# A change to a kernel

A Trainium2 kernel in raw Bass. Each change is traced through the code before it is run; then its result is given, and at the end why.

## The inputs

From the reference program:

~~~python
D_MODEL = 1024
BATCH = 1
SEQ = 256
DEPTH = 2
MEM_LEN = 256
XA_HEADS = 4
XA_HEAD_DIM = D_MODEL // XA_HEADS
D_FF = 256 * ((8 * D_MODEL // 3 + 255) // 256)
BRANCH_W = D_MODEL // 2
S5_GROUP = 16
S5_GROUPS = BRANCH_W // S5_GROUP
S5_STATE = 64
LRU_HEADS = 8
LRU_HEAD_DIM = BRANCH_W // LRU_HEADS
LRU_CONV = 4
LRU_C = 8.0
RW_HEAD_DIM = 64
RW_HEADS = BRANCH_W // RW_HEAD_DIM
RW_DECAY_RANK = 64
RW_A_RANK = 64
RW_GATE_RANK = 128
RW_COLS = 3 * BRANCH_W + RW_DECAY_RANK + RW_A_RANK + RW_GATE_RANK
N_BRANCH = 3
IN_COLS = BRANCH_W + 2 * BRANCH_W + RW_COLS + N_BRANCH * D_MODEL
IN_SPLITS = [BRANCH_W, 2 * BRANCH_W, 3 * BRANCH_W, 3 * BRANCH_W + RW_COLS]
RW_SPLITS = [BRANCH_W, 2 * BRANCH_W, 3 * BRANCH_W, 3 * BRANCH_W + RW_DECAY_RANK,
             3 * BRANCH_W + RW_DECAY_RANK + RW_A_RANK]
ALPHA = (2 * DEPTH) ** 0.25
BETA = (8 * DEPTH) ** -0.25
LN_EPS = 1e-5
RW_GN_EPS = 64e-5
kernel_name = "hybrid_s5_rglru_rwkv7_deepnorm_trunk"
~~~

The reference program's inputs, by name, type and shape:

~~~text
x: float32 [1, 256, 1024]
mem: float32 [1, 256, 1024]
ffn1_wg: float32 [2, 1024, 2816]
ffn1_wu: float32 [2, 1024, 2816]
ffn1_wd: float32 [2, 2816, 1024]
ln1_g: float32 [2, 1024]
ln1_b: float32 [2, 1024]
w_in: float32 [2, 1024, 6400]
s5_lam_re: float32 [2, 32, 64]
s5_lam_im: float32 [2, 32, 64]
s5_log_dt: float32 [2, 32]
s5_b_re: float32 [2, 32, 64, 16]
s5_b_im: float32 [2, 32, 64, 16]
s5_c_re: float32 [2, 32, 16, 64]
s5_c_im: float32 [2, 32, 16, 64]
s5_d: float32 [2, 512]
s5_glu_w1: float32 [2, 512, 1024]
s5_glu_w2: float32 [2, 512, 1024]
lru_conv_w: float32 [2, 4, 512]
lru_conv_b: float32 [2, 512]
lru_wa: float32 [2, 8, 64, 64]
lru_ba: float32 [2, 512]
lru_wx: float32 [2, 8, 64, 64]
lru_bx: float32 [2, 512]
lru_lambda: float32 [2, 512]
lru_w_out: float32 [2, 512, 1024]
rw_mu: float32 [2, 1792]
rw_w0: float32 [2, 512]
rw_w_up: float32 [2, 64, 512]
rw_a0: float32 [2, 512]
rw_a_up: float32 [2, 64, 512]
rw_g_up: float32 [2, 128, 512]
rw_k_k: float32 [2, 512]
rw_k_a: float32 [2, 512]
rw_r_k: float32 [2, 8, 64]
rw_ln_g: float32 [2, 512]
rw_ln_b: float32 [2, 512]
rw_w_out: float32 [2, 512, 1024]
mix_w_out: float32 [2, 1024, 1024]
ln2_g: float32 [2, 1024]
ln2_b: float32 [2, 1024]
xa_wq: float32 [2, 1024, 1024]
xa_wkv: float32 [2, 1024, 2048]
xa_wo: float32 [2, 1024, 1024]
ln3_g: float32 [2, 1024]
ln3_b: float32 [2, 1024]
ffn2_wg: float32 [2, 1024, 2816]
ffn2_wu: float32 [2, 1024, 2816]
ffn2_wd: float32 [2, 2816, 1024]
ln4_g: float32 [2, 1024]
ln4_b: float32 [2, 1024]
~~~

## The kernel

This version passes the check below. Parts that the changes do not touch are left out, as marked.

~~~python
from contextlib import ExitStack
import concourse.bass as bass
import numpy as np
from concourse import mybir
ALU = mybir.AluOpType
ACT = mybir.ActivationFunctionType
AX = mybir.AxisListType
F32 = mybir.dt.float32
F32R = mybir.dt.float32r
P = 128
D = 1024
T = 256
M = 256
L = 2
# ... lines 15 to 18 left out
NW = W // P
NT = T // P
H = T // 2
NS = 16
C = 64
# ... lines 24 to 29 left out
ALPHA = (2 * L) ** 0.25
# ... lines 31 to 36 left out
EDEC = float(np.exp(-0.5))
# ... lines 38 to 51 left out
    at, where = start, {}
# ... lines 53 to 93 left out
def plan():
    zs = [("z", j) for j in (0, 1, 6, 7, 8, 9, 10, 11, 12, 2, 3, 4, 5)]
    mid = [("gate", j) for j in range(4)] + [("w1", 0), ("w2", 0), ("w1", 1), ("w2", 1)]
# ... lines 97 to 103 stand in the diff
            "lru": 2, "rw": 2, "k": 1, "v": 1, "q": 1, "attn": 1}
NOT_WEIGHTS = ("attn", "rowsT", "cT", "bT", "k0", "s5o", "memT")
PLAN = plan()
FFN_KINDS = "gud"
PIECES = [(kind, j, m) for kind, j in PLAN if kind not in NOT_WEIGHTS for m in range(2)]
INDEX = {x: n for n, x in enumerate(PIECES)}
PLAIN = ("w1", "w2", "lru", "rw")
POOL_LO = [("g0", 0, 0), ("g1", 0, 0), ("z", 0, 0)]
# ... lines 112 to 121 left out
ZORD = [x[1] for x in PLAN if x[0] == "z"]
def trunk(nc, io, consts, out):
    with ExitStack() as ctx:
# ... lines 125 to 135 left out
        def sem(name, n=None):
            s = nc.alloc_semaphore(name)
            per_layer[s.name] = n
            return s
        def at(s, n):
            return s, layer[0] * per_layer[s.name] + n
# ... lines 142 to 176 left out
        def pc(name, k=0, n=1):
            a = (PCOL_A if name in PCOL_A else PCOL_B)[name][0]
            return pcol[:, a + k:a + k + n]
        xtok = view(xtok_t, 0, NT, D)
# ... lines 181 to 217 left out
        yT = view(reg_z, 1024, NW, T)
# ... lines 219 to 222 left out
        sw, ra = view(work, 1024, NW, T), view(work, 4096, NW, T)
        dec, rk, eN, eC = (view(reg_r, 1024 * i, NW, T) for i in range(4))
        eP = view(work, 5120, NW, T)
        lora_in = view(work, 9216, 2, T)
        xc = h_ = view(work, 4096, NW, T)
        a_, th_, gi_ = (view(work, 6144 + 1024 * i, NW, T) for i in range(3))
# ... lines 229 to 231 left out
        S0 = [view(reg_a, 5376 + 256 * i, NW, C) for i in range(2)]
        lnbc = view(work, 0, 2, D)
# ... lines 234 to 267 left out
        kkn = small_cols("kkn", 2 * NT * NW)
        nmax, rsum, rinv = (small_cols(n, 2 * XH) for n in ("nmax", "rsum", "rinv"))
        assert used[0] <= 512
        banks = [ctx.enter_context(nc.psum_tensor(f"bank{b}", [P, 512], F32)) for b in range(4)]
        upper = ctx.enter_context(nc.psum_tensor("banks4to7", [P, 2048], F32))
        banks += [upper[:, 512 * b:512 * b + 512] for b in range(4)]
        def bank(b, *dims):
            names = "abcd"[:len(dims)]
            if len(dims) <= 1:
                return banks[b][:, :]
            return banks[b][:, :].rearrange(f"p ({' '.join(names)}) -> p {' '.join(names)}",
                                            **{x: d for x, d in zip(names[1:], dims[1:])})
        def rota(kind, j, b=0):
# ... lines 281 to 292 left out
        s_piece = sem("piece_multiplied", len(PIECES))
# ... lines 294 to 304 left out
        s_lnw = sem("ln_weights_loaded", 128)
# ... lines 306 to 317 left out
        s_lnxa = sem("ln_normalised_act", 8)
# ... lines 319 to 325 stand in the diff
        s_bcT = sem("bc_turned", 6)
# ... lines 327 to 339 left out
        s_lg = sem("lru_gates_product", 2)
# ... lines 341 to 346 stand in the diff
        s_lora_in = sem("rwkv_lora_input", 2)
# ... lines 348 to 351 left out
        s_ss = sem("rwkv_kk_sums", 1)
        s_nrm = sem("rwkv_kk_sums_read", 1)
# ... lines 354 to 356 left out
        s_dec = sem("rwkv_decay_sums", 1)
        s_exp = sem("rwkv_exponentials", 3)
        s_rk = sem("rwkv_rk", 1)
        s_rks = sem("rwkv_rk_scaled", 4)
# ... lines 361 to 386 left out
        s_y = sem("rwkv_y", 4)
        s_ye = sem("rwkv_y_evac", 8)
# ... lines 389 to 471 left out
        def number(kind, j, m, l=None):
# ... lines 473 to 481 left out
        def split_index(kind, j, m=1, ahead=0, l=None, further=True):
# ... lines 483 to 488 left out
        def done_chunk(eng, kind, j):
            eng.wait_ge(*at(s_piece, INDEX[(kind, j, 1)] + 1))
# ... lines 491 to 493 left out
            def mark(self, ins, s):
                ins.then_inc(s, 1)
                self.n[s.name] = self.n.get(s.name, 0) + 1
                return self.n[s.name]
            def then(self, ins, s=None):
                s = s or self.chain
                self.eng.wait_ge(s, self.mark(ins, s))
        block = ctx.enter_context(nc.Block())
        @block.sync
        def _(sp):
            sp.dma_start(cst[:, 0:P], consts[:, 0:P]).then_inc(s_pre, 16)
            for t in range(NT):
                sp.dma_start(xtok[:, t, :], io["x"][0, t * P:(t + 1) * P, :]).then_inc(s_prex[t], 16)
# ... lines 507 to 543 left out
            def piece(l, n):
                kind, j, m = PIECES[n]
                n += l * len(PIECES)
                if n >= RAW:
                    sp.wait_ge(s_piece, n - RAW + 1)
# ... lines 549 to 567 left out
            for t in range(NT):
                sp.wait_ge(s_last[t], 1)
                sp.dma_start(out[0, t * P:(t + 1) * P, :], xtok[:, t, :]).then_inc(s_out, 16)
            sp.wait_ge(s_out, 16 * NT)
        @block.tensor
        def _(pe):
            mm = nc.tensor.matmul
# ... lines 575 to 592 left out
            def half_chunk(kind, j, m, src, ready=None):
# ... lines 594 to 611 left out
                last.then_inc(s_piece, 1)
            def first_chunk(kind, j, n):
# ... lines 614 to 628 left out
                for m in range(2):
# ... lines 630 to 639 left out
                    last.then_inc(s_piece, 1)
# ... lines 641 to 643 left out
            def token_piece(kind, j, m, src, first):
# ... lines 645 to 649 left out
                last.then_inc(s_piece, 1)
# ... lines 651 to 655 left out
            def token_last(kind, j, src):
                ws = [take(kind, j, m) for m in range(2)]
                for t in range(NT):
                    for h in range(2):
                        for m, w in enumerate(ws):
                            last = mm3(banks[4 + 2 * t + h][:, :], [x[:, held(kind, j) + m, t * P:(t + 1) * P] for x in src],
                                       [x[:, 0, 512 * h:512 * (h + 1)] for x in w], False, m == 1)
                            if t == 1 and h == 1:
                                last.then_inc(s_piece, 1)
# ... lines 665 to 690 left out
            def ln_turn(n, between=None):
# ... lines 692 to 698 left out
                last.then_inc(s_lnT, 1)
# ... lines 700 to 702 left out
                for b in (2, 3, 0, 1):
# ... lines 704 to 706 left out
                    turn(1, 2 * b + 1).then_inc(s_lnT, 1)
# ... lines 708 to 732 left out
            for l in range(L):
# ... lines 734 to 738 left out
                def z_chunk():
                    if len(zq) == len(ZORD):
                        first_chunk("z", zq.pop(0), 0)
                    else:
                        by_channel("z", zq.pop(0), xT)
# ... lines 744 to 758 left out
                def s5_out(t):
# ... lines 760 to 770 left out
                    for q in range(4):
                        r = slice(32 * q, 32 * q + 32)
                        mm(o[r, 0, :], k0T[r, t, :], zu2[r, t, :, 0], start=True, stop=False, skip_group_check=True)
# ... lines 774 to 781 left out
                z_chunk()
                s5_k0()
# ... lines 784 to 794 stand in the diff
                while zq:
                    if len(zq) == 1:
                        pe.wait_ge(*at(s_fwd, 8))
                        pe.wait_ge(*at(s_lora_in, 2))
                        for t in range(NW):
                            last = mm(bank(4 + t // 2, 2, T)[:, t % 2, :], ups[0:C, t * P:(t + 1) * P],
                                      lora_in[0:C, 0, :], start=True, stop=True)
                        last.then_inc(s_lora, 1)
                        for t in range(NW):
                            last = mm(bank(6 + t // 2, 2, T)[:, t % 2, :], ups[C:P, t * P:(t + 1) * P],
# ... lines 805 to 816 left out
                last.then_inc(s_ss, 1)
# ... lines 818 to 832 left out
                pe.wait_ge(*at(s_rks, NW))
# ... lines 834 to 863 left out
                for g in range(4):
                    if g == 0:
                        pe.wait_ge(*at(s_lga, 8))
# ... lines 867 to 965 left out
                        solve_V(1)
# ... lines 967 to 974 stand in the diff
                        r = slice(C * par, C * par + C)
                        last = mm(banks[4 + par][r, t * C:(t + 1) * C], G[:, 2 * q + par, 0:C], SV[:, c, h, :],
                                  start=(t == 0), stop=(c == 0), skip_group_check=True)
                    if c >= 1:
                        pe.wait_ge(*at(s_S, c))
                        for h in range(8):
                            t, par = h // 2, h % 2
                            r = slice(C * par, C * par + C)
                            last = mm(banks[4 + par][r, t * C:(t + 1) * C], AR[r, t, c, 0, :], S0[c % 2][r, t, :],
# ... lines 984 to 987 left out
                    for h in range(8):
                        t, par = h // 2, h % 2
                        r = slice(C * par, C * par + C)
                        last = mm(banks[6 + par][0:C, 256 + t * C:256 + (t + 1) * C], X_[r, t * NC + c, :],
# ... lines 992 to 995 left out
                    if c < NC - 1:
                        for h in range(8):
                            t, par = h // 2, h % 2
                            r = slice(C * par, C * par + C)
# ... lines 1000 to 1005 stand in the diff
                        r = slice(C * par, C * par + C)
                        o = banks[4 + par][r, 256 + t * C:256 + (t + 1) * C]
                        last = mm(o, SV[:, c, h, :], G[:, 2 * q + par, C:P], start=(t == 0), stop=(c == 0),
                                  skip_group_check=True)
                    if c >= 1:
                        for h in range(8):
                            t, par = h // 2, h % 2
                            r = slice(C * par, C * par + C)
                            last = mm(banks[4 + par][r, 256 + t * C:256 + (t + 1) * C], S0[c % 2][r, t, :],
                                      AR[r, t, c, 1, :], start=False, stop=True, skip_group_check=True)
                    last.then_inc(s_y, 1)
                pe.wait_ge(*at(s_ye, 2 * NC))
                for h in range(2):
                    last = mm(banks[4 + h][:, :], const("heads"), yT[:, 2 * h:2 * h + 2, :], start=True, stop=True)
# ... lines 1020 to 1028 left out
                def memory_values(j):
                    o = claim("v", j)
                    for m in range(2):
# ... lines 1032 to 1038 left out
                        last.then_inc(s_piece, 1)
# ... lines 1040 to 1114 left out
        def _(act):
            st = Steps(act, c_act)
            def f(o, i, func, **kw):
                return nc.scalar.activation(o, i, func, **kw)
            hi_at = [0]
            def hi_to(kind, j, m=1, ahead=0, l=None, further=True):
                while hi_at[0] <= split_index(kind, j, m, ahead, l, further):
                    i = hi_at[0]
                    if i >= SPLIT:
                        act.wait_ge(s_piece, SPLITS[i - SPLIT] + 1)
                    loaded(act, SPLITS[i])
                    st.mark(f(hi_flat(i), raw_flat(SPLITS[i]), ACT.Copy), s_hi)
                    hi_at[0] += 1
# ... lines 1128 to 1131 left out
            def ln(n):
                def affine(o, b):
                    for d in (2 * b, 2 * b + 1):
                        ins = f(o[:, d, :], bank(4 + b, 2, T)[:, d % 2, :], ACT.Identity, scale=pc(f"ln{n}_g", d),
                                bias=pc(f"ln{n}_b", d))
                    return ins
                for b in range(2):
                    act.wait_ge(*at(s_lnT, 5 * n + 4 + b))
                    st.mark(affine(xT[0], b), s_xha)
                for b in range(2):
                    st.mark(affine(xf, b), s_xTa)
# ... lines 1143 to 1162 left out
            for b in range(2):
                act.wait_ge(s_preT, 3 + b)
                f(xT[0][:, 2 * b:2 * b + 2, :], bank(4 + b, 2, T), ACT.Copy).then_inc(s_preA, 1)
            for l in range(L):
# ... lines 1167 to 1180 left out
                def prep_evac(kind, bs):
                    for b in bs:
# ... lines 1183 to 1186 left out
                        else:
                            ins = f(view(cT, 512 * b, 512), o, ACT.Copy, scale=-1.0 if b else 1.0)
                            if b == 0:
                                ins = f(cN[0].rearrange("p t c -> p (t c)"), o, ACT.Copy, scale=-1.0)
                        st.mark(ins, s_bce)
                steps = {2: [prep1], 4: [prep2, prep3], 5: [lambda: rotation(0, "u0", 5, 0)],
                         7: [lambda: rotation(1, "u0", 7, 0)], 9: [lambda: prep_evac("cT", (0, 1))]}
                for j in range(NF // 2):
                    if j in steps:
                        hi_to("g0", j)
                    for g in steps.get(j, ()):
                        g()
                    silu(0, j)
# ... lines 1200 to 1207 stand in the diff
                            .then_inc(s_lnw, 16)
                ln_weights(0)
                hi_to("z", ZORD[0], 0, further=False)
                normalise(0, 0)
                prep_evac("bT", (0, 1))
                hi_to("z", ZORD[0], further=False)
                normalise(0, 1)
                ln(0)
# ... lines 1216 to 1236 left out
                for g in range(2):
                    act.wait_ge(*at(s_lora, g + 1))
                    for t in range(NW):
                        st.mark(f((sw, ra)[g][:, t, :], bank(4 + 2 * g + t // 2, 2, T)[:, t % 2, :], ACT.Sigmoid,
                                  bias=pc("a0" if g else "w0", t)), s_lora_a)
                def gate_evac(j):
                    done_chunk(act, "gate", j)
                    if j >= 4:
                        act.wait_ge(*at(s_m, j - 3))
                    st.mark(f(gates[:, 2 * (j % 4):2 * (j % 4) + 2, :], bank(rota("gate", j), 2, T), ACT.Sigmoid),
                            s_gact)
# ... lines 1248 to 1275 stand in the diff
                act.wait_ge(*at(s_tok, 1))
                for b in range(2):
                    st.mark(f(BKtok[:, 4 * b:4 * b + 4, :], bank(4 + b, 4, P), ACT.Copy), s_toke)
                act.wait_ge(*at(s_tok, 2))
# ... lines 1280 to 1286 stand in the diff
                        st.mark(f((a_, gi_)[g][:, t, :], bank(4 + 2 * g + t // 2, 2, T)[:, t % 2, :], ACT.Sigmoid,
                                  bias=pc("bx" if g else "ba", t)), s_lga)
                act.wait_ge(*at(s_lga, 4))
                for t in range(NW):
                    st.mark(f(th_[:, t, :], a_[:, t, :], ACT.Tanh, scale=sp8[:, t:t + 1]), s_lth)
# ... lines 1292 to 1297 stand in the diff
                hi_to("gate", 5, 0)
                gate_evac(4)
                for i in range(5):
# ... lines 1301 to 1304 left out
                    if i == 4:
                        act.wait_ge(*at(s_V, 17))
                        st.mark(f(X_[:, 1::2, :], bank(7, 8, C), ACT.Copy), s_Va)
# ... lines 1308 to 1318 left out
                for c in range(NC):
                    hi_to("gate", 8 + c)
                    act.wait_ge(*at(s_Sa, c + 1))
                    for par in range(2):
                        ins = f(SV[0:C, c, par::2, :], bank(6 + par, 2, NW, C)[0:C, 1], ACT.Copy)
                    st.mark(ins, s_Sae)
                    hi_to("gate", 8 + c, ahead=1)
                    gate_evac(8 + c)
                    if c == 0:
                        done_chunk(act, "lru", 1)
                        act.dma_start(memtok, io["mem"][0].rearrange("(t p) d -> p t d", p=P)).then_inc(s_memld, 16)
                    act.wait_ge(*at(s_y, c + 1))
                    for par in range(2):
                        r = slice(C * par, C * par + C)
                        st.mark(f(yT[r, :, C * c:C * c + C], bank(4 + par, 2, NW, C)[r, 1], ACT.Copy), s_ye)
                hi_to("k", 0)
                for b in range(4):
                    act.wait_ge(*at(s_memT, b + 1))
                    st.mark(f(memT[0][:, 2 * b:2 * b + 2, :], bank(rota("memT", 0, b), 2, M), ACT.Copy), s_memTe)
                def k_evac(j):
                    done_chunk(act, "k", j)
                    st.mark(f(kmT[:, 2 * j:2 * j + 2, :], bank(rota("k", j), 2, M), ACT.Copy), s_kv)
                def v_evac(j):
                    done_chunk(act, "v", j)
                    st.mark(f(vm[:, :, 256 * j:256 * j + 256], bank(rota("v", j), 2, 256), ACT.Copy), s_kv)
                def merged_hi(j):
                    act.wait_ge(*at(s_m, 8 + j + 1))
                    st.mark(f(merged_r[0][:, 2 * j:2 * j + 2, :], merged[:, 2 * j:2 * j + 2, :], ACT.Copy), s_mh)
# ... lines 1347 to 1365 left out
                merged_hi(3)
# ... lines 1367 to 1380 stand in the diff
                    act.wait_ge(*at(s_mx, h + 1))
                    for t in range(NT):
                        k = NT * h + t
                        ins = f(attn_p[:, h, t, :], banks[rota("attn", h)][:, t * M:(t + 1) * M], ACT.Exp, bias=nmax[:, k:k + 1],
                                scale=1.0 / 16.0, accum_out=rsum[:, k:k + 1])
                    st.mark(ins, s_ex2)
                def q_evac(j):
                    done_chunk(act, "q", j)
                    st.mark(f(qT[:, 2 * j:2 * j + 2, :], bank(rota("q", j), 2, T), ACT.Copy), s_q)
# ... lines 1390 to 1441 left out
        def _(dve):
            st = Steps(dve, c_dve)
            v = nc.vector
            tt, ts, stt = v.tensor_tensor, v.tensor_scalar, v.scalar_tensor_tensor
            lo_at = [0]
            def lo_to(kind, j, m=1, ahead=0, l=None, further=True):
                while lo_at[0] <= split_index(kind, j, m, ahead, l, further):
                    i = lo_at[0]
                    if LO_AT[SPLITS[i]][0] == "dve":
                        dve.wait_ge(s_hi, i + 1)
# ... lines 1452 to 1460 stand in the diff
                            dve.wait_ge(*at(s_acc, 3 * n + 2 * t + h + 1))
                        else:
                            done_chunk(dve, kind, j)
                        x = xtok[:, t, 512 * h:512 * h + 512]
                        ins = stt(x, banks[4 + 2 * t + h][:, :], scale, x, ALU.mult, ALU.add)
                        if h == 1:
                            st.then(ins, s_lny)
                        else:
                            st.then(ins)
# ... lines 1470 to 1475 stand in the diff
                if n == 3 and layer[0] == L - 1:
                    st.then(ts(xtok[:, 1, :], xtok[:, 1, :], mv[1][:, 0:1], rstd[1], ALU.subtract, ALU.mult))
                    return
                x = xtok[:, 1, 512:D]
                st.mark(ts(x, x, mv[1][:, 0:1], rstd[1], ALU.subtract, ALU.mult), s_lnx)
                def affine(o, b):
                    for d in (2 * b, 2 * b + 1):
                        ins = ts(o[:, d, :], bank(4 + b, 2, T)[:, d % 2, :], pc(f"ln{n}_g", d), pc(f"ln{n}_b", d),
                                 ALU.mult, ALU.add)
                    return ins
                for piece in between:
                    lo_to(*piece, further=False)
                for b in range(2, 4):
                    dve.wait_ge(*at(s_lnT, 5 * n + b))
                    st.mark(affine(xT[0], b), s_xhd)
                for piece in after:
                    lo_to(*piece, further=False)
                for b in range(2, 4):
                    sl = slice(2 * b, 2 * b + 2)
                    st.then(affine(xf, b))
                    st.mark(tt(xT[1][:, sl, :], xf[:, sl, :], xT[0][:, sl, :], ALU.subtract), s_xTd)
# ... lines 1497 to 1520 left out
            def prep_a():
                lre, lim, lam = pc("lam_re", 0, NS), pc("lam_im", 0, NS), pc("lam", 0, NW)
# ... lines 1523 to 1547 left out
            def prep_b():
                lre, lim = pc("lam_re", 0, NS), pc("lam_im", 0, NS)
# ... lines 1550 to 1552 left out
                st.then(ts(t2, t1, -2.0, 1.0, ALU.mult, ALU.add))
# ... lines 1554 to 1556 left out
                lo_to("u0", 5)
                st.then(tt(nim, rho, t1, ALU.mult))
                st.then(ts(lbr, nre, 1.0, None, ALU.add))
                st.then(tt(rho2, rho, rho, ALU.mult))
                st.then(tt(t1, lre, lre, ALU.mult))
# ... lines 1562 to 1568 stand in the diff
                st.then(tt(fr, t1, den, ALU.mult))
                st.then(tt(t1, nim, lre, ALU.mult))
                st.then(tt(t2, nre, lim, ALU.mult))
# ... lines 1572 to 1598 left out
            for l in range(L):
                layer[0] = l
                for j in range(NF // 2):
                    lo_to("g0", j, 0)
# ... lines 1603 to 1608 left out
                    if j in (5, 7):
                        rotation_combine((j - 5) // 2, ("g0", j), ("u0", j, 0))
# ... lines 1611 to 1616 stand in the diff
                    sl = slice(4 * t + b, 4 * t + b + 3, 2)
                    cs, sn = (x[:, sl, :].unsqueeze(2).to_broadcast([P, 2, 2, H]) for x in (cosT, sinT))
# ... lines 1619 to 1633 left out
                    lo_to(*piece)
# ... lines 1635 to 1639 left out
                def s5_skip(t):
                    dve.wait_ge(*at(s_y5, t + 1))
# ... lines 1642 to 1649 stand in the diff
                        s5_half(t, b, ("z", ZORD[2 + 2 * t + b]))
                def shift(a, n):
                    before = shifted[:, 0:n, :]
                    st.then(tt(before, zrw[:, a:a + n, 0:T], zrw[:, a:a + n, 1:T + 1], ALU.subtract))
                    for t in range(n):
                        ins = stt(zrw[:, a + t, 1:T + 1], before[:, t, :], pc("mu", a + t), zrw[:, a + t, 1:T + 1],
                                  ALU.mult, ALU.add)
                        st.then(ins, s_shift)
                def convolve(t):
                    st.then(ts(xc[:, t, :], lx[:, t, 0:T], pc("conv_w", t), pc("conv_b", t), ALU.mult, ALU.add))
# ... lines 1660 to 1675 left out
                for t in range(NW):
                    ins = ts(kk[:, t, :], zrw[:, 4 + t, 1:T + 1], pc("k_k", t), None, ALU.mult)
                st.then(ins, s_kk)
                lo_to("z", ZORD[12], 0)
                shift(0, 4)
                lo_to("z", ZORD[12])
                lo_to("gate", 0, 0, further=False)
                shift(8, 4)
                lo_to("gate", 0, further=False)
                s5_skip(NW - 1)
                r_, k_, v_ = (zrw[:, a:a + 4, 1:T + 1] for a in (0, 4, 8))
                dve.wait_ge(*at(s_lora_a, 4))
# ... lines 1688 to 1711 stand in the diff
                dve.wait_ge(*at(s_y5d, NW))
                for t in range(NW):
                    tt(BK[:, t, :, 0, :], ra[:, t, :].rearrange("p (c s) -> p c s", c=NC),
                       eN[:, t, :].rearrange("p (c s) -> p c s", c=NC), ALU.mult)
                    tt(BK[:, t, :, 1, :], k_[:, t, :].rearrange("p (c s) -> p c s", c=NC),
                       eN[:, t, :].rearrange("p (c s) -> p c s", c=NC), ALU.mult)
                dve.wait_ge(*at(s_exp, 2))
                for t in range(NW):
# ... lines 1720 to 1726 stand in the diff
                             eC[:, t, :].rearrange("p (c s) -> p c s", c=NC), ALU.mult)
                st.then(v.tensor_copy(pC, split(eC)[:, :, :, C - 1]), s_ops)
                lo_to("gate", 3, further=False)
# ... lines 1730 to 1736 left out
                def merge(k):
                    j, b = (k % 4) // 2, k % 2
                    sl = slice(2 * (k % 4), 2 * (k % 4) + 2)
                    tmp = (glu if k < 4 else mtmp)[:, 2 * b:2 * b + 2, :]
                    if k < 4:
                        dve.wait_ge(*at(s_gact, k + 1))
                        dve.wait_ge(*at(s_glu, k + 1))
                        done_chunk(dve, "w1", j)
                        st.then(tt(tmp, tmp, bank(rota("w1", j, b), 2, T), ALU.mult))
                        st.then(tt(merged[:, sl, :], tmp, gates[:, sl, :], ALU.mult), s_m)
                        return
                    kind = "lru" if k < 8 else "rw"
                    dve.wait_ge(*at(s_gact, k + 1))
                    done_chunk(dve, kind, j)
                    st.then(tt(tmp, gates[:, sl, :], bank(rota(kind, j, b), 2, T), ALU.mult))
                    st.then(tt(merged[:, sl, :], merged[:, sl, :], tmp, ALU.add), s_m)
# ... lines 1753 to 1760 left out
                merge(0)
                merge(1)
                G4 = G.rearrange("p (q h) s -> p q h s", h=2)
                def masked_G(g):
                    dve.wait_ge(*at(s_G, g + 1))
# ... lines 1766 to 1775 stand in the diff
                masked_G(3)
                def lru(t):
                    st.then(v.tensor_tensor_scan(h_[:, t, :], a_[:, t, :], gi_[:, t, :], 0.0, ALU.mult, ALU.add))
# ... lines 1779 to 1784 left out
                dve.wait_ge(*at(s_N, 1))
# ... lines 1786 to 1797 stand in the diff
                dve.wait_ge(*at(s_Nb, 6))
# ... lines 1799 to 1805 stand in the diff
                for i in range(5):
# ... lines 1807 to 1810 left out
                    if i < 3:
                        lo_to("gate", 5 + i, further=False)
# ... lines 1813 to 1815 left out
                    if i == 4:
                        dve.wait_ge(*at(s_V, 18))
                        st.mark(v.tensor_copy(X_[:, 0::2, :], bank(6, 8, C)), s_Vd)
                        for k in range(4, 8):
                            merge(k)
                        break
                    dve.wait_ge(*at(s_W, 2 * i + 2))
# ... lines 1823 to 1832 stand in the diff
                    dve.wait_ge(*at(s_U, c + 1))
# ... lines 1834 to 1836 left out
                    lo_to("gate", 8 + c, further=False)
                    if c < NC - 1:
                        dve.wait_ge(*at(s_Sn, c + 1))
                        pcb = pC[:, :, c:c + 1].to_broadcast([P, NW, C])
                        src, new = bank(7, 2, NW, C)[:, 0], S0[(c + 1) % 2]
                        if c:
                            st.then(tt(new, src, S0[c % 2], ALU.add))
# ... lines 1844 to 1876 left out
                merge(8)
                merge(9)
# ... lines 1879 to 1881 left out
                merge(10)
                merge(11)
                lo_to("mix", 0, 0)
                merged_lo(2)
# ... lines 1886 to 1892 stand in the diff
                    k = slice(NT * h, NT * h + NT)
                    st.then(v.tensor_reduce(nmax[:, k], bank(rota("attn", h), NT, M), AX.X, ALU.max))
                    st.then(ts(nmax[:, k], nmax[:, k], -1.0 / 16.0, None, ALU.mult), s_mx)
                def normalise(h):
# ... lines 1897 to 1899 left out
                    for t in range(NT):
                        ins = ts(attn_p[:, h, t, :], attn_p[:, h, t, :], rinv[:, NT * h + t:NT * h + t + 1], None,
# ... lines 1902 to 1934 left out
            dve.wait_ge(*at(s_lnw, 32 * 4))
            st.then(tt(xtok[:, 1, :], xtok[:, 1, :], lnbc[:, 0, :], ALU.mult))
            tt(xtok[:, 1, :], xtok[:, 1, :], lnbc[:, 1, :], ALU.add).then_inc(s_last[1], 1)
        @block.gpsimd
        def _(pool):
# ... lines 1940 to 1944 left out
            def ln(n, first=None):
                final = n == 3 and layer[0] == L - 1
                if first:
                    piece_lo(*first)
                for t in range(NT):
                    pool.wait_ge(*at(s_lnv, NT * n + t + 1))
                    st.then(tt(rstd[t], vare[t], NEG_HALF, ALU.pow), s_lnr)
                    st.mark(g.tensor_scalar(nbias[t], mv[t][:, 0:1], rstd[t], -1.0, ALU.mult, ALU.mult), s_lnb)
                pool.wait_ge(*at(s_lnw, 32 * (n + 1)))
                if final:
                    pool.wait_ge(*at(s_lnxa, NT * n + 1))
                    st.then(tt(xtok[:, 0, :], xtok[:, 0, :], lnbc[:, 0, :], ALU.mult))
                    tt(xtok[:, 0, :], xtok[:, 0, :], lnbc[:, 1, :], ALU.add).then_inc(s_last[0], 1)
                    return
                for b in range(2):
                    pool.wait_ge(*at(s_xTa, 2 * n + b + 1))
                    sl = slice(2 * b, 2 * b + 2)
# ... lines 1962 to 1968 stand in the diff
                n = number(kind, j, m, l)
# ... lines 1970 to 1977 left out
            piece_lo("g0", 0, 0, 0)
            for l in range(L):
# ... lines 1980 to 1983 left out
                g.tensor_copy(prow[r0:r0 + NS, 0, :].rearrange("s (g q) -> s g q", g=2),
                              dt_raw[r0:r0 + NS, :].unsqueeze(2).to_broadcast([NS, 2, 64])).then_inc(s_dtx, 1)
# ... lines 1986 to 2026 left out
                pool.wait_ge(*at(s_nrm, 1))
# ... lines 2028 to 2057 left out
~~~

## The check

Each version is built for the chip and then run in the instruction-level simulator with its race detector on. The run must end, and the outputs must be finite and agree with the reference within bounds. A version can fail by a data race, a semaphore race, a deadlock, NaN or inf, wrong values, a read of memory that it has not written, or a refusal by the build. The simulator fills memory that was never written with NaN and refuses most reads of bytes that still belong to an earlier tile.

## Change 1, to the kernel above

~~~diff
--- before.py
+++ after.py
@@ -97,7 +97,7 @@
     mid += [("gate", j) for j in range(4, 8)] + [("lru", 0), ("lru", 1)] + [("gate", j) for j in range(8, 12)]
     mid += [("memT", 0)] + [("k", j) for j in range(4)] + [("v", 0), ("rw", 0), ("rw", 1), ("v", 1)]
     mid += [("mix", j) for j in range(4)] + [("v", 2), ("v", 3)]
-    zs = [zs[0], ("k0", 0)] + zs[1:5] + [("s5o", 0)] + zs[5:7] + [("s5o", 1)] + zs[7:9] + [("s5o", 2)] + zs[9:] + [("s5o", 3)]
+    zs = [zs[0], ("k0", 0)] + zs[1:6] + [("s5o", 0)] + zs[6:8] + [("s5o", 1)] + zs[8:10] + [("s5o", 2)] + zs[10:] + [("s5o", 3)]
     out = ffn_items(0) + [("bT", 0)] + zs + mid + [("q", j) for j in range(4)] + [("attn", h) for h in range(XH)]
     return out + [("wo", j) for j in range(4)] + ffn_items(1)
 BANKS_OF = {"rowsT": 1, "memT": 4, "cT": 2, "bT": 4, "k0": 1, "s5o": 1, "g0": 1, "u0": 1, "g1": 1, "u1": 1, "z": 1, "gate": 1, "w1": 2, "w2": 2,
@@ -319,7 +319,8 @@
         s_lnT = sem("ln_turned", 20)
         s_xTa = sem("xT_from_act", 8)
         s_xTd = sem("xT_from_dve", 8)
-        s_xg = sem("x_tok_gain_applied", 16)
+        s_xg = sem("x_tok_gain_applied", 14)
+        s_xgd = sem("x_tok_scaled_by_dve", 2)
         s_p1 = sem("prep_dve", 4)
         s_p2 = sem("prep_act", 6)
         s_p3 = sem("prep_pool", 6)
@@ -341,6 +342,7 @@
         s_lga = sem("lru_gates_act", 12)
         s_lth = sem("lru_tanh", 4)
         s_lq = sem("lru_square", 1)
+        s_gx = sem("lru_input_gated", 1)
         s_lm = sem("lru_multiplier", 1)
         s_yl = sem("lru_y", 4)
         s_shift = sem("rwkv_shifted", 14)
@@ -784,11 +786,12 @@
                 z_chunk()
                 s5_in(0)
                 for step in (("in", 1), None, ("out", 0), ("in", 2), None, ("out", 1), ("in", 3), None, ("out", 2), None):
-                    if step is None or step[0] == "in" and step[1] == 1:
+                    if step is None or step == ("in", 1):
+                        z_chunk()
                         z_chunk()
                     if step is None:
-                        z_chunk()
-                    elif step[0] == "in":
+                        continue
+                    if step[0] == "in":
                         s5_in(step[1])
                     else:
                         s5_out(step[1])
@@ -967,8 +970,6 @@
                 pe.wait_ge(*at(s_Va, 9))
                 pe.wait_ge(*at(s_Vd, 9))
                 for c in range(NC):
-                    if c >= 1:
-                        pe.wait_ge(*at(s_ye, 2 * c))
                     for h in range(8):
                         t, par = h // 2, h % 2
                         q = t * NC + c
@@ -1000,6 +1001,8 @@
                             last = mm(banks[7][r, t * C:(t + 1) * C], BKtok[:, t * NC + c, C * par:C * par + C],
                                       SV[:, c, h, :], start=True, stop=True)
                         last.then_inc(s_Sn, 1)
+                    if c >= 1:
+                        pe.wait_ge(*at(s_ye, 2 * c))
                     for h in range(8):
                         t, par = h // 2, h % 2
                         q = t * NC + c
@@ -1200,8 +1203,9 @@
                     hidden_hi(0, j)
                 def ln_weights(n):
                     if n or layer[0]:
-                        act.wait_ge(*at(s_xg, 2 * NT * n))
+                        act.wait_ge(*at(s_xg, max(4 * n - 2, 0)))
                     if n == 1:
+                        act.wait_ge(*at(s_xgd, 2))
                         act.wait_ge(*at(s_yrw, 1))
                     for k, x in enumerate("gb"):
                         act.dma_start(lnbc[:, k, :], io[f"ln{n + 1}_{x}"][l].unsqueeze(0).to_broadcast([P, D]))\
@@ -1248,28 +1252,26 @@
                 hi_to("gate", 1, 0)
                 gate_evac(0)
                 hi_to("gate", 2, 0)
-                gate_evac(1)
+                act.wait_ge(*at(s_rk, 1))
+                for t in range(NW):
+                    st.mark(f(rk[:, t, :], rk[:, t, :], ACT.Copy, scale=pc("r_k", t)), s_rks)
+                act.wait_ge(*at(s_dec, 1))
+                st.mark(f(eN, dec, ACT.Exp, scale=EDEC), s_exp)
+                st.mark(f(eP, sw, ACT.Exp, scale=-EDEC), s_exp)
+                st.mark(f(eC, dec, ACT.Exp, scale=-EDEC), s_exp)
                 act.wait_ge(*at(s_lora, 3))
                 for h in range(2):
                     st.mark(f(gRW[:, 2 * h:2 * h + 2, :], bank(6 + h, 2, T), ACT.Copy), s_lora_a)
                 hi_to("gate", 2)
-                act.wait_ge(*at(s_dec, 1))
-                st.mark(f(eN, dec, ACT.Exp, scale=EDEC), s_exp)
-                st.mark(f(eP, sw, ACT.Exp, scale=-EDEC), s_exp)
-                st.mark(f(eC, dec, ACT.Exp, scale=-EDEC), s_exp)
                 hi_to("gate", 3, 0)
-                act.wait_ge(*at(s_rk, 1))
-                for t in range(NW):
-                    st.mark(f(rk[:, t, :], rk[:, t, :], ACT.Copy, scale=pc("r_k", t)), s_rks)
-                hi_to("gate", 3)
                 for t in range(NW):
                     act.wait_ge(*at(s_y5d, t + 1))
                     st.mark(f(zu[:, t, :], zu[:, t, :], ACT.Gelu_apprx_tanh), s_ys5)
-                gate_evac(2)
-                gate_evac(3)
+                for j in range(1, 4):
+                    gate_evac(j)
                 def glu_sigmoid(j):
-                    done_chunk(act, "w2", j)
                     for b in range(2):
+                        act.wait_ge(*at(s_piece, INDEX[("w2", j, b)] + 1))
                         if j:
                             act.wait_ge(*at(s_m, b + 1))
                         st.mark(f(glu[:, 2 * b:2 * b + 2, :], bank(rota("w2", j, b), 2, T), ACT.Sigmoid), s_glu)
@@ -1280,7 +1282,7 @@
                 for b in range(2):
                     st.mark(f(SV[C:P, :, 2 * b:2 * b + 2, :], bank(4 + b, 4, 2, C)[C:P], ACT.Copy), s_toke)
                 glu_sigmoid(0)
-                hi_to("gate", 4, 0)
+                hi_to("gate", 4, 0, further=False)
                 for g in range(2):
                     act.wait_ge(*at(s_lg, g + 1))
                     for t in range(NW):
@@ -1292,6 +1294,7 @@
                 act.wait_ge(*at(s_lth, 4))
                 for t in range(NW):
                     st.mark(f(a_[:, t, :], a_[:, t, :], ACT.Exp, scale=sp8n[:, t:t + 1]), s_lga)
+                hi_to("gate", 4)
                 act.wait_ge(*at(s_lq, 1))
                 st.mark(f(th_, th_, ACT.Sqrt), s_lm)
                 glu_sigmoid(1)
@@ -1367,14 +1370,14 @@
                 hi_to("mix", 0)
                 v_evac(1)
                 hi_to("v", 2, 0, further=False)
+                hi_to("v", 2, 1, further=False)
+                hi_to("v", 3, 0, further=False)
                 normalise(1, 0)
-                hi_to("v", 2, 1, further=False)
+                hi_to("v", 3, 1, further=False)
                 normalise(1, 1)
-                hi_to("v", 3, 0, further=False)
                 v_evac(2)
-                hi_to("v", 3, 1, further=False)
+                hi_to("q", 0, 0, further=False)
                 ln(1)
-                hi_to("q", 0, 0)
                 v_evac(3)
                 hi_to("q", 0)
                 def softmax_exp(h):
@@ -1452,9 +1455,9 @@
                         n = SPLITS[i]
                         st.mark(tt(lo_flat(n), raw_flat(n), hi_flat(i), ALU.subtract), s_lo["dve"])
                     lo_at[0] += 1
-            def ln(n, kind, j, scale, after, within=(), between=()):
+            def ln(n, kind, j, scale, after, within=(), between=(), halfway=()):
                 if n or layer[0]:
-                    dve.wait_ge(*at(s_xg, 2 * NT * n))
+                    dve.wait_ge(*at(s_xg, max(4 * n - 2, 0)))
                 for t in range(NT):
                     for h in range(2):
                         if t == 0 or h == 0:
@@ -1470,6 +1473,9 @@
                         st.then(v.bn_stats(stats[t][:, 6 * h:6 * h + 6], x))
                     st.then(v.bn_aggr(mv[t], stats[t]))
                     st.mark(ts(vare[t], mv[t][:, 1:2], LNE, None, ALU.add), s_lnv)
+                    if t == 0:
+                        for piece in halfway:
+                            lo_to(*piece, further=False)
                 for piece in within:
                     lo_to(*piece, further=False)
                 dve.wait_ge(*at(s_lnr, NT * n + NT))
@@ -1562,7 +1568,8 @@
                 st.then(tt(t2, lim, lim, ALU.mult))
                 st.then(tt(den, t1, t2, ALU.add))
                 st.then(v.reciprocal(den, den))
-                lo_to("u0", 5, 1, 1)
+            def prep_c():
+                lre, lim = pc("lam_re", 0, NS), pc("lam_im", 0, NS)
                 st.then(tt(t1, nre, lre, ALU.mult))
                 st.then(tt(t2, nim, lim, ALU.mult))
                 st.then(tt(t1, t1, t2, ALU.add))
@@ -1611,6 +1618,9 @@
                     if j == 5:
                         prep_b()
                     hidden(0, j)
+                    if j == 5:
+                        lo_to("g0", 6, 0)
+                        prep_c()
                 lo_to("d0", NF // 2 - 1, further=False)
                 ln(0, "d0", NF // 2 - 1, 0.5 / ALPHA, [("z", ZORD[0])])
                 def s5_half(t, b, piece):
@@ -1642,8 +1652,13 @@
                     u = zu2[:, t].rearrange("p k j -> p j k")
                     y = banks[rota("s5o", t)][:, 0:T].rearrange("p (j k) -> p j k", j=2)
                     st.then(stt(u, u, pc("s5_d", t), y, ALU.mult, ALU.add), s_y5d)
+                lo_to("z", ZORD[1], further=False)
+                dve.wait_ge(*at(s_lnw, 32))
+                dve.wait_ge(*at(s_lnT, 5))
+                st.then(tt(xtok[:, 1, :], xtok[:, 1, :], lnbc[:, 0, :], ALU.mult), s_xgd)
+                st.then(tt(xtok[:, 1, :], xtok[:, 1, :], lnbc[:, 1, :], ALU.add), s_xgd)
                 lo_to("z", ZORD[1])
-                dve.wait_ge(*at(s_xg, 2 * NT))
+                dve.wait_ge(*at(s_xg, 2))
                 for t in range(NW):
                     for b in range(2):
                         lo_to("z", ZORD[2 + 2 * t + b], 0)
@@ -1688,24 +1703,25 @@
                 for t in range(NW):
                     ins = v.tensor_tensor_scan(dec[:, t, :], const("reset"), sw[:, t, :], 0.0, ALU.mult, ALU.add)
                 st.then(ins)
+                lo_to("gate", 1, 0, further=False)
                 st.then(tt(sw, dec, sw, ALU.subtract), s_dec)
-                lo_to("gate", 1, 0, further=False)
                 dve.wait_ge(*at(s_lora_a, 8))
                 for t in range(NW):
                     ins = ts(rk[:, t, :], ra[:, t, :], pc("k_a", t), omka[:, t:t + 1], ALU.mult, ALU.add)
                 st.then(ins)
+                dve.wait_ge(*at(s_ss, 1))
+                st.mark(ts(kkn, banks[4][:, 0:2 * NT * NW], 1e-12, None, ALU.add), s_nrm)
                 st.then(tt(k_, k_, rk, ALU.mult))
                 st.then(tt(rk, r_, k_, ALU.mult), s_rk)
                 lo_to("gate", 1, further=False)
-                dve.wait_ge(*at(s_ss, 1))
-                st.mark(ts(kkn, banks[4][:, 0:2 * NT * NW], 1e-12, None, ALU.add), s_nrm)
                 lo_to("gate", 2, 0, further=False)
+                lo_to("gate", 2, further=False)
                 dve.wait_ge(*at(s_kkb, 1))
                 for h in range(2):
                     ins = tt(kk[:, 2 * h:2 * h + 2, :], kk[:, 2 * h:2 * h + 2, :], bank(4 + h, 2, T), ALU.mult)
                 st.then(ins, s_kkn)
                 st.then(stt(ra, kk, -1.0, ra, ALU.mult, ALU.mult))
-                lo_to("gate", 2, further=False)
+                lo_to("gate", 3, 0, further=False)
                 def split(x):
                     return x.rearrange("p t (c s) -> p t c s", c=NC)
                 dve.wait_ge(*at(s_exp, 1))
@@ -1720,7 +1736,6 @@
                     ins = tt(AR[:, t, :, 0, :], kk[:, t, :].rearrange("p (c s) -> p c s", c=NC),
                              eP[:, t, :].rearrange("p (c s) -> p c s", c=NC), ALU.mult)
                 st.then(ins)
-                lo_to("gate", 3, 0, further=False)
                 dve.wait_ge(*at(s_exp, 3))
                 for t in range(NW):
                     ins = tt(AR[:, t, :, 1, :], r_[:, t, :].rearrange("p (c s) -> p c s", c=NC),
@@ -1766,10 +1781,12 @@
                     for par in range(2):
                         st.mark(tt(G4[:, 4 * g:4 * g + 4, par, :], bank(4 + 2 * (g % 2) + par, 4, P),
                                    const("maskG").unsqueeze(1).to_broadcast([P, 4, P]), ALU.mult), s_Ge)
+                dve.wait_ge(*at(s_lga, 8))
+                st.mark(tt(gi_, gi_, xc, ALU.mult), s_gx)
                 masked_G(0)
                 masked_G(1)
                 dve.wait_ge(*at(s_lga, 12))
-                st.then(tt(gi_, gi_, xc, ALU.mult))
+                dve.wait_ge(*at(s_gx, 1))
                 st.then(tt(h_, a_, a_, ALU.mult))
                 st.then(stt(th_, h_, 1.0, th_, ALU.add, ALU.mult), s_lq)
                 masked_G(2)
@@ -1786,12 +1803,13 @@
                 for par in range(2):
                     st.mark(tt(V_[:, par], bank(4 + par, 8, C),
                                const("off1T").unsqueeze(1).to_broadcast([P, NQ // 2, C]), ALU.mult), s_Nb)
+                merge(2)
                 for par in range(2):
                     dve.wait_ge(*at(s_N, 2 + par))
                     st.mark(tt(M_[C * par:C * par + C], *masked("strictT", par), ALU.mult), s_Nb)
                 lo_to("gate", 4, 0, further=False)
-                merge(2)
                 lo_to("gate", 4, further=False)
+                merge(3)
                 for par in range(2):
                     dve.wait_ge(*at(s_N, 4 + par))
                     st.mark(tt(W_[C * par:C * par + C], *masked("off1", par), ALU.mult), s_Nb)
@@ -1799,7 +1817,6 @@
                 st.then(tt(W_, W_, eye, ALU.add), s_Wi)
                 V16 = V_.rearrange("p a k c -> p (a k) c")
                 st.then(tt(V16, V16, eye, ALU.add), s_Vi)
-                merge(3)
                 lo_to("gate", 5, 0, further=False)
                 dve.wait_ge(*at(s_lm, 1))
                 st.then(tt(gi_, gi_, th_, ALU.mult))
@@ -1823,10 +1840,10 @@
                     st.mark(v.tensor_copy(W_[:, 0::2, :], bank(6, 8, C)), s_Wd)
                     dve.wait_ge(*at(s_V, 4 * i + 2))
                     st.mark(v.tensor_copy(V_[C:P, 0], bank(5, 8, C)[C:P]), s_Vd)
+                    if i < 2:
+                        lo_to("gate", 6 + i, 0, further=False)
                     dve.wait_ge(*at(s_V, 4 * i + 4))
                     st.mark(v.tensor_copy(V_[C:P, 1], bank(7, 8, C)[C:P]), s_Vd)
-                    if i < 2:
-                        lo_to("gate", 6 + i, 0, further=False)
                     if i == 3:
                         lo_to("gate", 8, further=False)
                 for c in range(NC):
@@ -1886,7 +1903,7 @@
                 lo_to("mix", 0)
                 merged_lo(3)
                 lo_to("v", 2, 0, further=False)
-                ln(1, "mix", 3, 1.0 / ALPHA, [("v", 3)], [("v", 2)], [("v", 3, 0)])
+                ln(1, "mix", 3, 1.0 / ALPHA, [("q", 0, 0)], [("v", 3, 0)], [("v", 3)], [("v", 2)])
                 lo_to("q", 0)
                 def score_max(h):
                     dve.wait_ge(*at(s_sc, h + 1))
@@ -1962,7 +1979,7 @@
                     st.mark(tt(xT[1][:, sl, :], xf[:, sl, :], xT[0][:, sl, :], ALU.subtract), s_xTp)
                 pool.wait_ge(*at(s_xTd, 2 * n + 2))
                 pool.wait_ge(*at(s_lnT, 5 * n + 5))
-                for t in range(NT):
+                for t in range(NT if n else 1):
                     st.then(tt(xtok[:, t, :], xtok[:, t, :], lnbc[:, 0, :], ALU.mult), s_xg)
                     st.then(tt(xtok[:, t, :], xtok[:, t, :], lnbc[:, 1, :], ALU.add), s_xg)
             def piece_lo(kind, j, m, l=None):
~~~

### Trace

1. Hunks in order.
- `plan`: the s5o items move later among the z chunks (`rota` banks).
- `s_xg` goes 16 to 14, with new `s_xgd` (2) and `s_gx` (1).
- PE z/s5 loop: two `z_chunk()` before `("in", 1)`.
- PE chunk loop: the `s_ye` wait moves from before U to before y (banks 4, 5).
- ACT: `ln_weights` waits; rk, exp and gate evacuation order; `glu_sigmoid` waits per half; `hi_to` positions.
- DVE: `ln` gets `halfway` and a new `s_xg` count; `prep_c` is split out; token tile 1 is scaled on DVE; `lo_to` calls, `s_nrm`, the `gi_` product, and merges 2 and 3 move.
- Pool: `range(NT if n else 1)`.

2. z order. The calls are one before `s5_k0`, one before `s5_in(0)`, two before `("in", 1)`, and two at the first None. That is 1+1+2+2 = 6 chunks before out 0, matching `zs[0]` plus `zs[1:6]`. The next None steps give 6:8, 8:10 and 10:12, leaving one for `while zq`, where `len(zq) == 1` still holds once. The plan and the PE agree. Weight pieces keep their order because only non-weights moved.

3. Does the earlier chunk `ZORD[3]` deadlock? PE needs it before `s5_in(1)`. DVE supplies `ZORD[2 + 2t + b]`, so index 3 falls in t = 0, whose s5 half needs `s5_in(0)`, already issued. Indices 4 and 5 fall in t = 1 and are needed only after `s5_in(1)`. At t = 3, indices 8 and 9 follow `s5_in(3)`. No cycle among the printed lines.

4. `s_xg` arithmetic. Pool makes 2 increments for n = 0 and 4 each for n = 1, 2, 3, giving 2+4+4+4 = 14, the new layer stride. The waits `max(4n-2, 0)` give 0, 2, 6, 10, the totals before each n. In layer 1 the n = 0 wait is 14, all of layer 0. The DVE wait of 2 matches the n = 0 work on tile 0. The counts close.

5. The DVE scaling of `xtok[:, 1]`. The gain is loaded: `s_lnw` 32 covers both DMAs, and a full multiple is what the Trainium skill's page "DMA: Bandwidth & Descriptors" asks for. The next `ln_weights(1)` increments cannot fill that count, because ACT first waits `s_xgd` 2. PE's reads of the tile end at `s_lnT` 5, which DVE waits for. The two products are chained by `st.then`. The bias product is finished before DVE's later residual read. `lnbc` overlaps `sw` (work from column 1024, lnbc to 2048). ACT writes `sw` after `s_lora`, which needs `s_lora_in`; the incrementing line of `s_lora_in` is left out, so that corner is not fully visible.

6. `s_gx`. DVE multiplies `gi_` by `xc` after `s_lga` 8. ACT's first eight `s_lga` marks are the sigmoids into `a_` and `gi_`, so `gi_` is complete. `xc` shares bytes with `h_`, and `h_` is written only after `s_gx` 1 is waited for. Later `a_` exponentials do not touch `gi_`. Closes.

7. ACT's rk before exp. `s_rk` comes from DVE after `s_dec`, `s_lora_a` 8 and now `s_ss`. The eight `s_lora_a` marks precede this code on ACT. `s_rks` operates on `rk` in place after `s_rk`. DVE's `k_ * rk` is finished first, because both products use `st.then`. Evacuation of gate 1 is delayed, and whether PE claims its bank before `s_ss` or `s_lora` 3 is in left-out lines. `hi_to("gate", 3)` is removed, and whether `hi_to("gate", 3, 0)` reaches m = 1 depends on the left-out `split_index`. No verdict rests on these.

8. `glu_sigmoid` waits for `INDEX[("w2", j, b)] + 1`. `w2` has two banks and half b reads `rota("w2", j, b)`. If a half chunk fills its own bank, the read is ordered; the body of `half_chunk` is left out.

9. The moved `s_ye` wait, by hand. At c = 0, PE writes U into `banks[4 + par][r, t*C:(t+1)*C]`, columns 0 to 255, and later y into columns 256 to 511 of the same banks and rows, then increments `s_y` to 1. ACT waits for that and runs `f(yT[r, :, C*c:C*c+C], bank(4 + par, 2, NW, C)[r, 1], ACT.Copy)`, reading columns 256 to 511 of bank 4 on partitions 0-63 and of bank 5 on 64-127, then marks `s_ye` 1 and 2.

10. At c = 1 the loop now opens directly with U: `mm(banks[4 + par][r, t*C:(t+1)*C], G[...], SV[:, c, h, :], start=(t == 0), ...)`. h = 0 writes bank 4, partitions 0-63; h = 1 writes bank 5, partitions 64-127. Does any wait between the y matmuls of c = 0 and these stop them? The old one, `pe.wait_ge(*at(s_ye, 2 * c))`, value 2, is now after Sn. The next wait, `s_S` 1, comes after all eight U matmuls and is DVE's signal about `S0`.

11. Could an earlier wait imply the evacuation? ACT's Sa evacuation for c = 0 precedes its y evacuation, so the wait for `s_Sae` 1 says nothing of it. Earlier waits in c = 0 precede `s_y` 1, without which ACT cannot start. So ACT's read for c = 0 and PE's U writes for c = 1 are unordered. The same holds at c = 2 and at c = NC-1.

12. Do different columns save it? The byte ranges are disjoint: 256-511 against 0-255. The start flag clears only bits, and y's accumulation is finished. But the Trainium skill's page "PSUM — Partial Sum Buffer" says a TensorE write and a ScalarE read in the same bank and quadrant collide even at disjoint columns, with wrong data for the reader. Here bank and quadrants are identical. PE is free to issue U as soon as y is issued, exactly when ACT begins to read, so the overlap is real and not merely formal.

13. The second half of the move. y of c = 1 writes columns 256 onward after `s_ye` 2, so the same-column hazard is closed. Only the bank hazard opened.

14. Remaining places. The `prep_c` split redefines `lre` and `lim`, and runs in program order after `prep_b`. The DVE `s_nrm` read of bank 4 still follows `s_ss`. Merges 2 and 3 stay in order, so `s_m` counts hold. `ln(1, ...)` arguments match the new signature.

15. Weighing. The counting changes close. The fault that shows in printed lines is the bank overlap of PE's U matmuls with ACT's y copy, open at every c >= 1 on every schedule because no wait orders them. Deadlock from delayed gate evacuation is only possible and rests on unseen lines. The forecast is a PSUM bank conflict, reported as a race.

Verdict before the run: it fails with a data race (chance of passing: 14 in 100).

### Result

The version failed with a data race.

~~~text
PsumBankConflict: PSUM bank conflict (core 0): Activation READ(banks4to7) and the earlier PE WRITE(banks4to7) both use PSUM bank 4, partitions 0-31, and nothing orders them: the earlier instruction is PE instruction #3463 and engine Activation is only synchronized with PE instructions through #3456.
Prior Instruction I-4873 :  PE Matmult out=[dt.float32@banks4to7_set+192:[[2048, 64], [1, 64]]] in=[dt.float32@region_r_56_set+7040:[[8192, 128], [1, 64]], dt.float32@region_r_56_set+3328:[[8192, 128], [1, 64]]] start_tensor_calc=False stop_tensor_calc=False tile_size=(128, 64) tile_position=(0, 0) 
Current Instruction I-14724 : ACT Activation wait:S[rwkv_y]>=1 out=[dt.float32@region_z_57_set+1024:[[6688, 64], [256, 4], [1, 64]]] in=[dt.float32@banks4to7_set+256:[[2048, 64], [1, 256]], 0, 1, 0] func=ActivationFunctionType.Copy  update:S[rwkv_y_evac]++1
~~~

## Trying a fix

Steps 9 to 12 found it. PE #3463 is the c = 1 U matmul for h = 6 (bank 4, column 192); the ACT copy waits `rwkv_y` >= 1, covering PE only through #3456. The `s_ye` wait must precede U, which opens the bank; that also covers y.

~~~diff
--- before.py
+++ after.py
@@ -971,4 +971,6 @@
                 pe.wait_ge(*at(s_Vd, 9))
                 for c in range(NC):
+                    if c >= 1:
+                        pe.wait_ge(*at(s_ye, 2 * c))
                     for h in range(8):
                         t, par = h // 2, h % 2
@@ -1002,6 +1004,4 @@
                                       SV[:, c, h, :], start=True, stop=True)
                         last.then_inc(s_Sn, 1)
-                    if c >= 1:
-                        pe.wait_ge(*at(s_ye, 2 * c))
                     for h in range(8):
                         t, par = h // 2, h % 2
~~~

For every c >= 1, PE now waits for both y copies of the previous chunk before U enters banks 4 and 5, so read and write are ordered. The wait stands where the passing kernel had it, and no count changes, so a new deadlock there is unlikely. The remaining risk is a second fault behind the first: the reordered `hi_to` and `lo_to` calls around `ln(1)`, or layer 1, whose left-out lines could hide a cycle. Chance of passing: 82 in 100.

The patched version passed the check.

The run confirms that the wait before U orders the bank, and no second fault showed; it proves no other hunk singly, and the patched version was not run on a chip. It cures the fault by taking back one move of the change, the two lines of the `s_ye` wait, and gives up the possible overlap of U and the Sa matmuls with the previous y copy. `must precede U` holds only while both share bank and quadrant.

## Why change 1 failed

The deciding rule is in the message and on the Trainium skill's page "PSUM — Partial Sum Buffer": two engines may not use one bank and quadrant at once, even at disjoint columns. Before the change, `pe.wait_ge(*at(s_ye, 2 * c))` stood above U and kept these lines apart. Below U and the S matmuls it no longer ordered U. A chip would be harmed whenever write and read overlap.

The trace in hindsight. The decisive steps were 10 and 12, and their finding holds: U opens the chunk before any wait for the copies, and disjoint columns do not help. Only the words "exactly when ACT begins to read" in step 12 say too much: nothing fixes that moment, so whether the two overlap in a given run depends on timing. Step 5 calls the bias instruction on `xtok[:, 1, :]` a product; it is an `ALU.add`, and the order that the step gives it is right. Recounted, the z chunks before out 0 are 1+1+2+2 = 6, `s_xg` makes 2+4+4+4 = 14 and the first two groups of `s_lga` 4+4 = 8, as traced.

Steps 5, 7 and 8 left doubts over left-out lines: `s_lora_in`, the delayed gate evacuation, `split_index` and `half_chunk`. Step 15 kept a deadlock as merely possible. The patched version keeps all those edits and ran to the end, so the check found no fault there; that says nothing of a chip.

To carry over. When a wait for another engine's PSUM access is moved later, check every PSUM access it no longer covers by bank and 32-partition quadrant, not by column. Accesses of two different engines to one bank, reads included, can stay unordered only if they lie in different quadrants.
